# A change to a kernel

A Trainium2 kernel in Tile. Each change is traced through the code before it is run; then its result is given, and at the end why.

## The inputs

From the reference program:

~~~python
D_MODEL = 1024
BATCH = 1
SEQ = 1024
DEPTH = 2
N_MIXERS = 2
N_A_LAYERS = (DEPTH + 1) // 2
N_B_LAYERS = DEPTH // 2
HGRN_EXPAND = 128
HGRN_HEADS = D_MODEL // HGRN_EXPAND
HGRN_HEAD_K = HGRN_EXPAND
HGRN_HEAD_V = D_MODEL // HGRN_HEADS
HGRN_CHUNK = 32
CONV_WIDTH = 31
D_FF = 4 * D_MODEL
DEEPNORM_ALPHA = (2.0 * DEPTH) ** 0.25
DEEPNORM_BETA = (8.0 * DEPTH) ** -0.25
LN_EPS = 1e-5
RMS_EPS = 1e-6
GATE_EPS = 1e-6
kernel_name = "hgrn2_conformer_interleaved_deepnorm"
_drawn_inputs = setup_inputs
def setup_inputs(seed: int = 0) -> dict:
    key = jax.random.key(seed)
    ks = jax.random.split(key, 20)
    D, F, K = D_MODEL, D_FF, CONV_WIDTH
    beta = DEEPNORM_BETA
    def nrm(k, shape, scale):
        return jax.random.normal(k, shape, jnp.float32) * scale
    x = nrm(ks[0], (BATCH, SEQ, D), 1.0)
    ln_mix_g = 1.0 + nrm(ks[1], (DEPTH, D), 0.02)
    ln_mix_b = nrm(ks[2], (DEPTH, D), 0.02)
    ln_ffn_g = 1.0 + nrm(ks[3], (DEPTH, D), 0.02)
    ln_ffn_b = nrm(ks[4], (DEPTH, D), 0.02)
    ffn_w1 = nrm(ks[5], (DEPTH, D, F), D ** -0.5 * beta)
    ffn_w2 = nrm(ks[6], (DEPTH, F, D), F ** -0.5 * beta)
    col_scale = jnp.concatenate([jnp.ones((2 * D,), jnp.float32), jnp.full((D,), beta, jnp.float32),
                                 jnp.ones((D,), jnp.float32)])
    a_w_in = nrm(ks[7], (N_A_LAYERS, D, 4 * D), D ** -0.5) * col_scale
    a_lb_logits = nrm(ks[8], (N_A_LAYERS, D), 0.5)
    a_norm_g = 1.0 + nrm(ks[9], (N_A_LAYERS, D), 0.02)
    a_w_out = nrm(ks[10], (N_A_LAYERS, D, D), D ** -0.5 * beta)
    b_w_pw1 = nrm(ks[11], (N_B_LAYERS, D, 2 * D), D ** -0.5)
    b_b_pw1 = nrm(ks[12], (N_B_LAYERS, 2 * D), 0.02)
    b_w_dw = nrm(ks[13], (N_B_LAYERS, K, D), K ** -0.5)
    b_b_dw = nrm(ks[14], (N_B_LAYERS, D), 0.02)
    b_ln_g = 1.0 + nrm(ks[15], (N_B_LAYERS, D), 0.02)
    b_ln_b = nrm(ks[16], (N_B_LAYERS, D), 0.02)
    b_w_pw2 = nrm(ks[17], (N_B_LAYERS, D, D), D ** -0.5 * beta)
    b_b_pw2 = nrm(ks[18], (N_B_LAYERS, D), 0.02)
    return {"x": x, "ln_mix_g": ln_mix_g, "ln_mix_b": ln_mix_b, "ln_ffn_g": ln_ffn_g, "ln_ffn_b": ln_ffn_b,
            "ffn_w1": ffn_w1, "ffn_w2": ffn_w2,
            "a_w_in": a_w_in, "a_lb_logits": a_lb_logits, "a_norm_g": a_norm_g, "a_w_out": a_w_out,
            "b_w_pw1": b_w_pw1, "b_b_pw1": b_b_pw1, "b_w_dw": b_w_dw, "b_b_dw": b_b_dw,
            "b_ln_g": b_ln_g, "b_ln_b": b_ln_b, "b_w_pw2": b_w_pw2, "b_b_pw2": b_b_pw2}
def setup_inputs(seed=0):
    import zlib
    import numpy as np
    out = dict(_drawn_inputs(seed))
    spreads = {}
    factors = {'a_norm_g': 8.0,
     'b_b_pw1': 8.0,
     'b_b_dw': 7.133,
     'b_ln_g': 8.0,
     'b_ln_b': 8.0,
     'b_b_pw2': 4.16}
    for name, (base, spread) in spreads.items():
        noise = np.random.default_rng([zlib.crc32(name.encode()), seed]).standard_normal(out[name].shape)
        drawn = base * np.exp(spread * noise) if base else spread * noise
        out[name] = __import__('jax').numpy.asarray(drawn.astype(out[name].dtype))
    for name, factor in factors.items():
        out[name] = (out[name] * factor).astype(out[name].dtype)
    return out
~~~

## The kernel

This version passes the check below. Parts that the changes do not touch are left out, as marked.

~~~python
from contextlib import ExitStack
from math import prod
import concourse.bass as bass
import concourse.tile as tile
from concourse import mybir
from concourse.masks import make_identity
F32 = mybir.dt.float32
F32R = mybir.dt.float32r
I32 = mybir.dt.int32
AF = mybir.ActivationFunctionType
ALU = mybir.AluOpType
PSUM = bass.MemoryType.PSUM
# ... lines 13 to 15 left out
KB = D // P
H = 8
HT = 512
# ... lines 19 to 22 left out
NEAR = 2
ALPHA = 4.0 ** 0.25
# ... lines 25 to 38 left out
        self.views, self.at = list(views), 0
# ... lines 40 to 42 left out
class Slots:
    def __init__(self, nc, vector, slots, raws=None, spare=None, rate=0, when=()):
        self.nc, self.vector, self.slots, self.raws = nc, vector, slots, raws
        self.queue, self.todo, self.behind = [], [], []
        self.spare, self.rate, self.when, self.made = spare, rate, when, 0
    def plan(self, aps):
        self.todo.extend(aps)
    def split(self, slot, raw, c=slice(None)):
        self.nc.scalar.copy(out=slot[:, 0, c], in_=raw[:, c])
        self.vector.tensor_tensor(out=slot[:, 1, c], in0=raw[:, c], in1=slot[:, 0, c].bitcast(F32), op=ALU.subtract)
    def load(self, pieces=1):
        src, slot = self.todo.pop(0), self.slots()
# ... lines 55 to 60 left out
        raw = self.raws() if self.raws else slot[:, 1].bitcast(F32)
# ... lines 62 to 70 left out
    def count(self, slot):
        if self.spare:
            self.made += 1
            if self.made in self.when and self.made * self.rate // 8 > (self.made - 1) * self.rate // 8:
                self.spare(slot[:, 1, :1].bitcast(F32))
    def ahead(self, n):
        while self.todo and len(self.queue) < n:
            for _ in self.load():
                pass
    def take(self, n=1):
        self.ahead(n)
        got, self.queue = self.queue[:n], self.queue[n:]
        return got
class Forms(Slots):
    def __init__(self, nc, vector, slots, raws, sums, spare=None, rate=0, when=()):
        super().__init__(nc, vector, slots, raws, spare, rate, when)
        self.sums = sums
    def form(self, raw):
        slot = self.slots()
        self.split(slot, raw)
        self.queue.append(slot)
        self.count(slot)
    def add(self, x, y, out=None):
        out = self.sums() if out is None else out
        self.vector.tensor_tensor(out=out, in0=x, in1=y, op=ALU.add)
        return out
    def unit(self, aps, skip=0):
        a = []
        for ap in aps:
            a.append(self.raws())
            self.nc.sync.dma_start(out=a[-1], in_=ap)
        for x in a[skip:2]:
            self.form(x)
            yield
        s1 = self.add(a[2], a[3])
        s2 = self.add(s1, a[0])
        self.form(s2)
        yield
        self.form(s1)
        yield
        s2 = self.add(s2, a[1], s2)
        self.form(self.add(a[0], a[2], a[2]))
        yield
        self.form(s2)
        yield
        self.form(a[3])
        yield
    def ahead(self, n):
        while self.todo and len(self.queue) < n:
            units = self.todo[0]
            if isinstance(units[0], tuple):
                units = self.todo[0] = [self.unit(*u) for u in units]
            if all([next(u, units) is None for u in units]):
                continue
            self.todo.pop(0)
class LateForms(Forms):
    turned = True
    def unit(self, aps):
        a = []
        for ap in aps:
            a.append(self.raws())
            self.nc.sync.dma_start(out=a[-1], in_=ap)
        self.add(a[0], a[2], a[0])
        s = self.add(a[0], a[3])
        first, self.turned = self.turned, False
        if first:
            self.form(self.add(a[1], s, a[1]))
            yield
        self.form(s)
        yield
        self.form(self.add(a[2], a[3], a[2]))
        yield
        if not first:
            self.form(self.add(a[1], s, a[1]))
            yield
        self.form(a[0])
        yield
        self.form(a[3])
        yield
class Clocked:
    def __init__(self, engine, clock, cost):
        self.engine, self.clock, self.cost = engine, clock, cost
    def __getattr__(self, name):
        op = getattr(self.engine, name)
        def timed(*args, **kw):
            self.clock[0] += self.cost(name, args, kw)
            return op(*args, **kw)
        return timed
WAIT = object()
class Background:
    def __init__(self):
        self.jobs, self.pooled, self.chores = [], [], []
        self.pe, self.dve, self.pool, self.margin, self.hold = [0.0], [0.0], [0.0], 0.0, False
    def pump(self):
        now = self.pe[0] - self.margin
        while True:
            busy = False
            for jobs, clock in ((self.pooled, self.pool), (self.jobs, self.dve)):
                if jobs and clock[0] < now and not (self.hold and clock is self.pool):
                    busy |= self.step(jobs)
            if not busy:
                break
        for clock in (self.pool, self.dve):
            clock[0] = max(clock[0], now)
    @staticmethod
    def step(jobs):
        at = next(jobs[0], jobs)
        if at is jobs:
            jobs.pop(0)
        return at is not WAIT
    def flush(self, job):
        for jobs in (self.pooled, self.jobs):
            while job in jobs:
                self.step(jobs)
    def chore(self):
        if self.chores:
            self.chores.pop(0)()
    def done(self):
        while self.chores:
            self.chore()
def columns(ap):
    return prod(ap.shape[1:])
def vector_cost(name, args, kw):
    return 0.13 + columns(kw["out"] if "out" in kw else args[0]) / 900 if name != "bn_stats" else 0.65
def pool_cost(name, args, kw):
    return 0.1 + columns(kw["out"] if "out" in kw else args[0]) / 410
def tensor_cost(name, args, kw):
    return 0.013 + columns(args[0]) / 2390 if name == "matmul" else 0.112
def body(ctx, tc, d, out):
    nc = tc.nc
    cst = ctx.enter_context(tc.tile_pool(name="cst", bufs=1))
    stat = ctx.enter_context(tc.tile_pool(name="stat", bufs=4))
    dram = ctx.enter_context(tc.tile_pool(name="dram", bufs=1, space=bass.MemoryType.DRAM))
    space = ctx.enter_context(tc.tile_pool(name="space", bufs=1)).ring(KBYTES * 1024)
# ... lines 205 to 210 stand in the diff
                space.tile([P, (top - edge[0]) // 4], F32, name="gap")
            edge[0] = 0
        if at > edge[0]:
            space.tile([P, (at - edge[0]) // 4], F32, name="gap")
        edge[0] = at + (prod(shape) + 7) // 8 * 32
        return space.tile([P, *shape], dt, name=name)
    def ring(kbs, shape, name, dt=F32):
        return Ring([view(kb, shape, dt, name) for kb in kbs])
    def run(kb, n, size):
        return [kb + i * size for i in range(n)]
    def slots(kbs, name):
        return ring(kbs, (2, 1024), name, F32R)
    def raws(kbs, name="raw"):
        return ring(kbs, (1024,), name)
    def bank(ids):
        return Ring([banks[:, i] for i in ids])
    class Room:
        def __init__(self, parts, want):
            self.rings = {}
            parts = [list(p) for p in parts]
            for name, (shape, n, *dt) in sorted(want.items(), key=lambda w: -prod(w[1][0])):
                kb, at = (prod(shape) + 7) // 8 / 32, []
                for _ in range(n):
                    part = next(p for p in parts if p[1] - p[0] >= kb)
                    at.append(part[0])
                    part[0] += kb
                self.rings[name] = ring(at, shape, name, *dt)
        def __call__(self, name):
            return self.rings[name]()
    bg = Background()
    vector = Clocked(nc.vector, bg.dve, vector_cost)
    tensor = Clocked(nc.tensor, bg.pe, tensor_cost)
    pool = Clocked(nc.gpsimd, bg.pool, pool_cost)
    rings = {"mm": bank((0, 1, 2)), "aux": bank((3, 4))}
    def acc():
        return rings["mm"]()
    def aux():
        return rings["aux"]().rearrange("p (a b) -> p a b", a=NTB)
    def product(ps, parts, start=True):
        n = len(parts)
        for i, ((lh, ll), (rh, rl)) in enumerate(parts):
            tensor.matmul(ps, lh, rh, start=start and i == 0, stop=False, skip_group_check=not start)
            tensor.matmul(ps, lh, rl, start=False, stop=False, skip_group_check=not start)
            tensor.matmul(ps, ll, rh, start=False, stop=i == n - 1, skip_group_check=not start)
        bg.chore()
        bg.pump()
    def products(pss, lists):
        n = len(lists[0])
        for i in range(n):
            for ps, parts in zip(pss, lists):
                (lh, ll), (rh, rl) = parts[i]
                tensor.matmul(ps, lh, rh, start=i == 0, stop=False)
                tensor.matmul(ps, lh, rl, start=False, stop=False)
                tensor.matmul(ps, ll, rh, start=False, stop=i == n - 1)
    def two(t, *rest):
        return t[(slice(None), 0) + rest], t[(slice(None), 1) + rest]
    def narrow(w, xt):
        return [(two(w, slice(k * P, (k + 1) * P)), two(xt, k)) for k in range(KB)]
    def wide(xt, t, ws):
        return [(two(xt, k, slice(t * P, (t + 1) * P)), two(ws[k // 2], slice((k % 2) * HT, (k % 2 + 1) * HT))) for k in range(KB)]
    def half_x(kb, name):
        return view(kb, (2, KB, HT), F32R, name)
    order = ExitStack()
    order.enter_context(tc.manual_schedule(engines={getattr(mybir.EngineType, e) for e in ("PE", "Pool", "SP", "DVE", "Activation")}))
    par = cst.tile([P, NPAR], F32, name="par")
    ident = cst.tile([P, P], F32, name="ident")
    wide_t, rows = (HT,), (NTB, P)
    XF, VS, VO = {}, {}, {}
    x00, x10, x01, x11, t6 = [view(kb, (4, HT), F32, "xr") for kb in run(112, 5, 8)]
    a0, a1, a2, a3, s5 = [view(kb, (2, 1024), F32, "vr") for kb in run(152, 5, 8)]
    vd = [[dram.tile([P, NTB, HT], F32, name=f"vd{m}{n}") for n in range(2)] for m in range(2)]
    ticks, waiting = [0], []
    def later(n, job):
        if n:
            waiting.append((ticks[0] + n, job))
        else:
            job()
# ... lines 288 to 293 left out
    sums = {}
    def block_sums(name, layer, c, after=None, gap=0, adds=None):
        t = sums[name, layer, c] = dram.tile([4, P, 1024], F32, name=f"sum_{name}{layer}{c}")
        v, w = t.rearrange("a p n -> p a n"), d[name][layer, c].rearrange("a p n -> p a n")
        queue = nc.sync if after is not None else nc.gpsimd
        if adds is not None:
            def copies(rows, after):
                nc.sync.dma_start(out=t[0:4:2, rows.start, 0:1], in_=after)
                queue.dma_start(out=v[rows, 0:2], in_=w[rows, 0:4:2])
                queue.dma_start(out=v[rows, 2:4], in_=w[rows, 0:2])
            copies(slice(16, P), after)
            adds.append(lambda after: copies(slice(0, 16), after))
            adds.append(lambda after: nc.gpsimd.dma_start(out=v[:, 0:2], in_=w[:, 2:4], accum_op=ALU.add))
            for i in (2, 3):
                adds.append(lambda after, i=i: nc.gpsimd.dma_start(out=v[:, i], in_=v[:, i - 1], accum_op=ALU.add, max_dma_last_dim=4096))
            return
        if after is not None:
            nc.sync.dma_start(out=t[0:4:2, 0, 0:1], in_=after)
        queue.dma_start(out=v[:, 0:2], in_=w[:, 0:4:2])
        later(gap // 2, lambda: queue.dma_start(out=v[:, 2:4], in_=w[:, 0:2]))
# ... lines 314 to 316 left out
        for i, part in enumerate(parts):
            later((i + 1) * gap, part)
    to_sum = [(*of, c) for of in (("w2", 0), ("w2", 1)) for c in range(NFC)]
    def sum_set(of):
        name, layer, c = of
        t = sums[of] = dram.tile([4, P, 1024], F32, name=f"sum_{name}{layer}{c}")
        v, w = t.rearrange("a p n -> p a n"), d[name][layer, c].rearrange("a p n -> p a n")
        def copy(k):
            return lambda: nc.gpsimd.dma_start(out=v[:, 2 * k : 2 * k + 2], in_=w[:, 0 : 4 - 2 * k : 2 - k])
        def chained(i):
            return lambda: nc.gpsimd.dma_start(out=v[:, i], in_=v[:, i - 1], accum_op=ALU.add, max_dma_last_dim=4096)
        return [copy(0), copy(1), lambda: nc.gpsimd.dma_start(out=v[:, 0:2], in_=w[:, 2:4], accum_op=ALU.add), chained(2), chained(3)]
# ... lines 329 to 338 left out
    def sum_pieces(name, layer, c):
        t = sums[name, layer, c] = dram.tile([4, P, 1024], F32, name=f"sum_{name}{layer}{c}")
        v, w = t.rearrange("a p n -> p a n"), d[name][layer, c].rearrange("a p n -> p a n")
        def copy(i, q):
            def go(after):
                nc.sync.dma_start(out=t[i : i + 1, 0, 0:1], in_=after)
                nc.sync.dma_start(out=v[:, i], in_=w[:, q])
            return go
        def add(out, x, **kw):
            return lambda after: nc.gpsimd.dma_start(out=out, in_=x, accum_op=ALU.add, **kw)
        def chained(i):
            return add(v[:, i], v[:, i - 1], max_dma_last_dim=4096)
        return [copy(0, 0), copy(1, 2), add(v[:, 0:2], w[:, 2:4]), copy(2, 0), chained(2), copy(3, 1), chained(3)]
    def form(name, layer, c, i):
        w, t = d[name][layer, c], sums[name, layer, c]
        return {1: w[0], 2: w[1], 6: t[2], 5: t[1], 7: t[0], 3: t[3], 4: w[3]}[i]
    def cut(hi, lo, raw):
        nc.scalar.copy(out=hi, in_=raw)
        vector.tensor_tensor(out=lo, in0=raw, in1=hi.bitcast(F32), op=ALU.subtract)
    def form_x(i):
        XF[i] = view({1: 0, 2: 16, 6: 32, 5: 48, 7: 64, 3: 80, 4: 96}[i], (2, 4, HT), F32R, f"xf{i}")
    def form_v(i):
        at = {1: (80, 88), 2: (96, 104), 5: (192, 200), 6: (208, 80), 7: (192, 200), 3: (208, 184), 4: (192, 200)}[i]
        VS[i] = [view(kb, (2, 1024), F32R, "vw") for kb in at]
    def outs_v(i):
        VO[i] = [view({1: 64, 6: 144, 5: 112, 4: 136}[i] + 2 * t, wide_t, F32, "vo") for t in range(NTB)]
# ... lines 365 to 381 left out
    def v_out(i, t):
        ps = banks[:, 4 + t] if i in (2, 5, 3) else banks[:, t]
        o = VO[{1: 1, 2: 1, 6: 6, 3: 6, 5: 5, 7: 5, 4: 4}[i]][t]
        if i in (1, 6, 5):
            nc.scalar.copy(out=o, in_=ps)
# ... lines 387 to 475 left out
    free = [view(kb, wide_t, F32, "pr") for kb in run(112, 5, 2)]
    total = view(122, wide_t, F32, "total")
# ... lines 478 to 484 left out
    def make_form(wait=1):
        p, i = divmod(at_form[0], 7)
        if p == len(PAIRS):
            return
        at_form[0] += 1
        i, b, s = ORDER[i], [blocks_of.get((p, k)) for k in range(4)], fs()
        hi, lo = s[:, 0], s[:, 1]
        made.append(s)
        def plus(out, x, y):
            vector.tensor_tensor(out=out, in0=x, in1=y, op=ALU.add)
        raw = total if i == 6 else b[{1: 0, 2: 1, 5: 2, 7: 0, 3: 1, 4: 3}[i]]
        def low():
            vector.tensor_tensor(out=lo, in0=raw, in1=hi.bitcast(F32), op=ALU.subtract)
            if i == 2:
                plus(b[0], b[0], b[2])
                plus(total, b[0], b[3])
                plus(b[2], b[2], b[3])
            elif i == 6:
                plus(b[1], b[1], total)
            if i in (5, 7, 3, 4):
                free.append(raw)
                load_block()
        def high():
            nc.scalar.copy(out=hi, in_=raw)
            later(wait, low)
        high()
    level_ps, out_ps = (banks[:, k : k + 2].rearrange("p k (a b) -> p (k a) b", b=P) for k in (3, 5))
    state_ps = banks[:, 7].rearrange("p (a b) -> p a b", b=P)
    qk, gates, vts = {}, {}, {}
    def mul(o, a, b):
        vector.tensor_tensor(out=o, in0=a, in1=b, op=ALU.mult)
    def cutout(t, at, dims):
        return bass.AP(tensor=t.tensor, offset=t.offset + at, ap=[t.ap[0], *dims])
    def load_values(i, at=None):
        h, half = divmod(i, 2)
        vts[i] = vs() if at is None else at
        nc.sync.dma_start(out=vts[i], in_=vd[h // 4][half][:, :, h % 4 * P : (h % 4 + 1) * P])
    def recurrence(h):
        B = qk[h]
        Q, K = B[:, 0], B[:, 1]
        n2 = 2 * HT
        F, T = p1("f"), p1("T")
        fours = F.rearrange("p (b s) -> p b s", s=4)
        totals = {4: fours[:, :, 3]}
        at = 0
        for n in (8, 16, 32, 64, 128):
            totals[n] = T[:, at : at + n2 // n]
            at += n2 // n
        def total(n):
            t = totals[n].rearrange("p (b s) -> p s b", s=2)
            mul(totals[2 * n], t[:, 0], t[:, 1])
        def scale(n):
            nb = n2 // (2 * n)
            o, step = cutout(Q, n, [[n2 - n, 2], [2 * n, nb], [1, n]]), 4 if n == 4 else 1
            mul(o, o, cutout(totals[n], 0, [[step, 2], [2 * step, nb], [0, n]]))
        def levels(i, a, b):
            for s in range(0, n2, 32):
                c, r = divmod(s, P)
                tensor.matmul(level_ps[r : r + 32, c, 32 * i : 32 * i + 32], a[:, s : s + 32], b[:, s : s + 32], start=True, stop=True)
        def put(i):
            near = mask[:, i : i + 1, :].to_broadcast([P, 2 * NTB, 32]).bitcast(I32)
            vector.copy_predicated(blocks, near, level_ps[:, :, 32 * i : 32 * i + 32])
        def lay(r):
            nc.scalar.copy(out=A[r : r + 32, :, r : r + 32], in_=blocks[r : r + 32])
        def far(r):
            nc.scalar.copy(out=A[r : r + 32, :, r + 32 :], in_=level_ps[r : r + 32, :, r + 32 :])
        vector.tensor_scalar(out=F, in0=K, scalar1=GATE_EPS, scalar2=None, op0=ALU.max)
        later(1, lambda: nc.scalar.activation(K, K, AF.Identity, bias=qs, scale=-QSCALE))
        yield
        pairs, kpairs, kfours = F.rearrange("p (b s) -> p b s", s=2), K.rearrange("p (b s) -> p b s", s=2), K.rearrange("p (b s) -> p b s", s=4)
        mul(kpairs[:, :, 0], kpairs[:, :, 0], pairs[:, :, 1])
        mul(pairs[:, :, 1], pairs[:, :, 1], pairs[:, :, 0])
        yield
        mul(kfours[:, :, :2], kfours[:, :, :2], fours[:, :, 3:].to_broadcast([P, 2 * P, 2]))
        mul(fours[:, :, 2:], fours[:, :, 2:], fours[:, :, 1:2].to_broadcast([P, 2 * P, 2]))
        mul(Q, Q, F)
        yield
        rt, kd = p1("rt"), p1("kd")
        other, mine = [[n2 - 4, 2], [8, P], [1, 4]], [[n2 + 4, 2], [8, P], [1, 4]]
        vector.reciprocal(rt, totals[4])
        nc.scalar.copy(out=cutout(kd, 4, other), in_=cutout(B, 4, other))
        yield
        mul(cutout(kd, 0, mine), cutout(B, 0, mine), cutout(rt, 0, [[1, 2], [2, P], [0, 4]]))
        scale(4)
        yield
        total(4)
        total(8)
        yield
        levels(1, K, Q)
        levels(0, kd[:, 1], kd[:, 0])
        total(16)
        later(1, lambda: (scale(8), put(1)))
        yield
        total(32)
        later(1, lambda: put(0))
        yield
        if h == H - 1:
            load_values(2 * h, F[:, :HT].rearrange("p (a b) -> p a b", a=NTB))
        levels(2, K, Q)
        total(64)
        later(1, lambda: (scale(16), put(2)))
        yield
        for n in (32, 64):
            for s in range(0, n2, 2 * n):
                c, r = divmod(s, P)
                for q in range(0, n, 32):
                    tensor.matmul(level_ps[r + q : r + q + 32, c, r + n : r + 2 * n], K[:, s + q : s + q + 32], Q[:, s + n : s + 2 * n], start=True, stop=True)
            if n == 32:
                later(1, lambda: scale(32))
                later(2, lambda: [lay(r) for r in range(0, P, 32)])
                yield
        dec = p1("dec")
        later(1, lambda: (scale(64), vector.tensor_copy(out=dec, in_=totals[P])))
        later(2, lambda: [far(r) for r in range(0, P - 32, 32)])
        yield
        yield
        nk = 2 * NTB - 1
        for c in range(nk):
            tensor.transpose(out_ps[:, c, :], K[:, c * P : (c + 1) * P], ident)
        kt = p1("kt")
        later(1, lambda: [nc.scalar.copy(out=kt[:, c], in_=out_ps[:, c]) for c in (slice(NTB), slice(NTB, nk))])
        if h == H - 1:
            load_values(2 * h + 1, F[:, HT:].rearrange("p (a b) -> p a b", a=NTB))
        yield
        o, on = p1("o"), kt.rearrange("p a b -> p (a b)")
        ready, states = set(), [None]
        def settle(half):
            ss = stat.tile([P, 2, 4], F32, tag="ss", name="ss")
            cs = range(half * NTB, half * NTB + NTB)
            for c in cs:
                nc.scalar.activation(o[:, c], out_ps[:, c, :], AF.Square, scale=1.0 / QSCALE, accum_out=ss[:, 0, c % NTB : c % NTB + 1])
            nc.gpsimd.tensor_scalar(out=ss[:, 1], in0=ss[:, 0], scalar1=1.0 / P, scalar2=RMS_EPS, op0=ALU.mult, op1=ALU.add)
            power_m_half(ss[:, 0], ss[:, 1], 4)
            def rest():
                for c in cs:
                    nc.scalar.activation(o[:, c], out_ps[:, c, :], AF.Copy, scale=ss[:, 0, c % NTB : c % NTB + 1])
                later(1, lambda: ready.add(half))
            later(4, rest)
        def give(half):
            while half not in ready:
                tick()
            part, cs = slice(half * HT, (half + 1) * HT), slice(half * NTB, half * NTB + NTB)
            for c in range(half * NTB, half * NTB + NTB):
                tensor.transpose(out_ps[:, c, :], o[:, c], ident)
            def end():
                nc.scalar.activation(on[:, part], out_ps[:, cs].rearrange("p a b -> p (a b)"), AF.Copy, scale=nrm[:, h : h + 1])
                if h == H - 1:
                    lastly[half] = on[:, part]
                    done[h, half] = ticks[0]
                else:
                    later(2, store)
            def store():
                nc.sync.dma_start(out=od[h][half], in_=on[:, part])
                done[h, half] = ticks[0]
            later(1, end)
        def values(c):
            return vts[2 * h + c // NTB][:, c % NTB]
        def outer(cs):
# ... lines 643 to 658 left out
        later(1, lambda: chain(range(NTB)))
# ... lines 660 to 662 left out
        later(1, lambda: (chain(range(NTB, nk)), settle(0)))
        yield
        attend(range(NTB, 2 * NTB))
        later(1, lambda: (settle(1), sum_some(7)))
# ... lines 667 to 677 left out
        at = owners["at"] % 4
        owners["at"] += 1
        assert owners.get(at) not in gates, owners[at]
# ... lines 681 to 683 left out
    def silu(out, t, then):
        sg = p1("sq")
        nc.scalar.activation(sg, t, AF.Sigmoid)
        later(2, lambda: (mul(out, t, sg), then()))
    def evacuate(p, i, st, ps):
# ... lines 689 to 695 left out
        if i in (1, 6, 5):
            st[i] = take()
            nc.scalar.copy(out=st[i][0], in_=ps)
# ... lines 699 to 706 left out
        if i == 4:
# ... lines 708 to 713 left out
            later(2, lambda: (vector.scalar_tensor_tensor(out=t, in0=ps, scalar=-1.0, in1=sg, op0=ALU.mult, op1=ALU.mult), gate(t, at)()))
            return
        t, at = st[{2: 1, 7: 5, 3: 6}[i]]
# ... lines 717 to 720 left out
        if kind == "g":
            later(2, lambda: silu(t, t, gate(t, at)))
        elif m == 0:
            later(2, lambda: silu(qk[j][:, 0, part], t, lambda: None))
        else:
            later(2, lambda: gated_key(t, 1.0))
    turn_of = {"z": 0, "a": 1, "b": 2}
    def pair_product(p, i, f, st):
        ps = banks[:, st["banks"]["a" if i == 2 else "b" if i in (5, 3) else "z"]]
        for k in range(4):
# ... lines 731 to 735 left out
            if k == 3:
                later(1 if p == len(PAIRS) - 1 and i in (3, 4) else 3, lambda: evacuate(p, i, st, ps))
            slot()
    def step():
# ... lines 740 to 747 left out
        for one in list(active):
# ... lines 749 to 752 left out
            later(1 if one is not active[0] and one[2] <= 6 else 0, go)
# ... lines 754 to 761 left out
    def gate_turn():
# ... lines 763 to 769 left out
        if loaded and loaded[0][0] in gates and loaded[0][2] <= now - 9 and not chain_due:
# ... lines 771 to 776 left out
            later(2, store)
    oT, ws = [None, None], [[None] * 4, [None] * 4]
    def part_in(hi, lo, src):
        nc.scalar.copy(out=hi, in_=src)
        later(2, lambda: vector.tensor_tensor(out=lo, in0=src, in1=hi.bitcast(F32), op=ALU.subtract))
    staged = {}
    def fetch(n, kb):
        for i in range(4):
            staged[n, i] = view(kb + 4 * i, (1024,), F32, "raw")
            nc.sync.dma_start(out=staged[n, i], in_=d["wout"][n, i])
    def split_w(n, i, kb):
        ws[n][i] = view(kb, (2, 1024), F32R, "w")
        part_in(ws[n][i][:, 0], ws[n][i][:, 1], staged[n, i])
    def heads_in(half, a, b, kb):
        staged[half] = staged.get(half) or [view(kb + 4 * i, (2, HT), F32, "back") for i in range(3)]
# ... lines 792 to 803 left out
    def last_in(h, half, u):
        g = gates.pop((h, half))
        mul(u, u, g)
        later(1, lambda: part_in(oT[half][0][:, 0, h], oT[half][0][:, 1, h], u))
    def seam():
# ... lines 809 to 818 left out
        for n, job in plan:
            later(n, job)
# ... lines 821 to 824 left out
    fs.views.append(view(160, (2, HT), F32R, "fs"))
    two_t, chunks = (2 * HT,), (2 * NTB, P)
    p1 = Room(
        ((144, 152), (164, 172), (136, 144), (172, KBYTES)),
        {
            "qk": ((2, 2 * HT), 3), "kd": ((2, 2 * HT), 1), "at": (chunks, 1), "f": (two_t, 1), "o": (chunks, 1), "T": ((2 * P,), 1), "kt": (chunks, 1), "t": (wide_t, 4),
# ... lines 831 to 843 left out
    for p, (kind, j) in enumerate(PAIRS):
# ... lines 845 to 851 left out
        for i in ORDER:
# ... lines 853 to 857 left out
            later(2, make_form)
            if (p, ORDER.index(i)) in ((0, 1), (1, 0), (1, 6)):
                block_sums(*first.pop(0), gap=12)
        if kind == "q":
            later(4, lambda j=j: recs.append(j))
# ... lines 863 to 877 left out
    def split(hi, lo, ps, scale=None):
        if scale is None:
            nc.scalar.copy(out=hi, in_=ps)
# ... lines 881 to 884 left out
    def vec(kb, name, layer):
        t = view(kb, (D,), F32, name)
        nc.sync.dma_start(out=t, in_=d[name][layer].partition_broadcast(P))
        return t
    def gain(kb, name, layer):
        return vec(kb, f"{name}_g", layer), vec(kb + 4, f"{name}_b", layer)
# ... lines 891 to 932 left out
    ahead = [("wpw1", (j, i)) for j in range(KB) for i in (1, 0)] + [("wpw2", (n, k)) for n in range(2) for k in range(4)] + [("w1", (i,)) for i in range(4 * NEAR)] + [("w1q", (1, c, i)) for c in range(NEAR, NEAR + 3) for i in range(2)]
# ... lines 934 to 947 left out
    y = [view(160 + 16 * h, (NTB, D), F32, "y") for h in range(2)][::-1]
# ... lines 949 to 951 left out
    late_x = {4: view(212, (4, HT), F32, "x4")}
    early = [Slots(nc, vector, slots((204,), "fw"), raws((0,))), Slots(nc, vector, slots((112, 120), "fw"), raws((96, 100)))]
    early.append(Slots(nc, vector, slots((144,), "fw"), raws((152,))))
    xf = {i: view(kb, (2, 4, HT), F32R, f"x1f{i}") for i, kb in ((6, 0), (5, 16), (3, 32), (1, 64), (2, 80), (7, 96), (4, 128))}
# ... lines 956 to 961 left out
    def of(x, t, i=slice(None)):
# ... lines 963 to 984 left out
    def x1_second(t):
        s, pt = spot(t, 1), turned(y[1][:, t, :], 4)
        minus_both(s, temp[t], pt)
        nc.scalar.copy(out=of(late_x[3], t), in_=pt)
# ... lines 989 to 993 left out
    def x1_late(i, k):
        nc.gpsimd.tensor_copy(out=xf[i][:, 0, k, :1], in_=fw.queue[0][:, 1, :1].bitcast(F32))
        split(xf[i][:, 0, k : k + 2], xf[i][:, 1, k : k + 2], late_x[i][:, k : k + 2])
    def x1_block(half, t):
# ... lines 998 to 1002 left out
        if t == 0:
            bg.done()
            late_x.update({i: view(kb, (4, HT), F32, "xl") for i, kb in ((7, 176), (3, 184))})
        if t < NTB - 1:
            bg.chores += [lambda: x1_first(t), lambda: x1_second(t)]
    for half in range(2):
        for t, n in early_out + ((0, 1), (1, 1), (3, 0), (2, 1), (3, 1)) if half == 0 else [(t, n) for t in range(NTB) for n in range(2)]:
# ... lines 1010 to 1014 left out
            if n == 1:
                if half == 1 and t == 0:
                    early[0].ahead(1)
# ... lines 1018 to 1020 left out
    for e in early[1:]:
        e.ahead(2)
# ... lines 1023 to 1025 left out
    class Up:
        def __init__(self):
            self.layer, self.xf, self.turned = 0, xf, None
            self.zs, self.ws = bank((0, 1, 2, 5)), bank((6, 7))
            self.c = ring(run(56, 4, 2), wide_t, "c")
            self.hr = ring(run(168, 2, 8), (2, 2, HT), "hr")
            self.t = ring(run(184, 4, 2), (2, 256), "ht")
# ... lines 1033 to 1042 left out
        def form(self, c, i, f, copies=None, late=False):
            u = self.of.setdefault(c, {})
            opens, turned = (1, 2, 3 if c == self.turned else 5), c == self.turned
            for q in range(2):
# ... lines 1047 to 1053 left out
                if i in (1, 6, opens[2]):
                    t = u[i, q] = (copies or self.c)()
                    nc.scalar.copy(out=t, in_=ps)
# ... lines 1057 to 1081 left out
    class LateUp(Up):
        def __init__(self, xs):
# ... lines 1084 to 1087 left out
            self.t = ring(run(112, 4, 2), (2, 256), "ht")
# ... lines 1089 to 1097 left out
        def begin(self, c):
            u = self.of[c]
            for q in range(2):
                u["z", q] = self.zs()
                nc.scalar.copy(out=u["z", q], in_=u["p"][:, q])
    def soon(c, w, st, xs):
# ... lines 1104 to 1106 left out
        for i in (1, 2):
            (f,) = w.take(1)
            for q, ps in enumerate(pss):
                product(ps, [(two(f, slice((q * 4 + k) * P, (q * 4 + k + 1) * P)), two(xs[i], k)) for k in range(4)], i == 1)
                if i == 1:
                    nc.scalar.copy(out=v[:, q, 0], in_=ps)
# ... lines 1113 to 1116 left out
            w.ahead(3)
        nc.sync.dma_start(out=ha[c].rearrange("p (a n) -> p a n", n=256), in_=hr)
    def up_half(layer, c, half, w, st, xt, then=()):
# ... lines 1120 to 1123 left out
        for j in range(4):
# ... lines 1125 to 1127 left out
            w.ahead(3)
# ... lines 1129 to 1141 left out
            store(layer, c, i, None, src)
    def plan_down(layer, fw, fh):
        fw.plan([form("w2", layer, c, i) for i in ORDER for c in range(NFC)])
        fh.plan([hf[layer][c][i] for i in ORDER for c in range(NFC)])
    def down_all(y, fw, fh, after, then, first):
        z, w = [banks[:, gi] for gi in range(4)], [banks[:, 4 + gi] for gi in range(4)]
        place = {1: (0, 0, ALU.add), 2: (0, 0, ALU.add), 6: (0, 1, ALU.add), 5: (1, 1, ALU.subtract), 7: (1, 1, ALU.subtract)}
        place.update({3: (0, 1, ALU.add), 4: (1, 0, ALU.subtract)})
        def one(gi, i, f, h, start=False):
            half, tb = divmod(gi, 2)
            def tok(q):
                return slice(q * HT + half * 256 + tb * P, q * HT + half * 256 + (tb + 1) * P)
            parts = [(two(hp, tok(q)), two(fp, slice(q * HT, (q + 1) * HT))) for fp, hp in zip(f, h) for q in range(2)]
            product((w if i in (2, 5, 3) else z)[gi], parts, start)
        def into(gi, i):
            half, tb = divmod(gi, 2)
            m, n, op = place[i]
            yv, ps = y[half][:, n * 2 + tb, m * HT : (m + 1) * HT], (w if i in (2, 5, 3) else z)[gi]
            if i in (1, 6, 5, 4):
                vector.scalar_tensor_tensor(out=yv, in0=yv, scalar=ALPHA, in1=ps, op0=ALU.mult, op1=op)
            else:
                vector.tensor_tensor(out=yv, in0=yv, in1=ps, op=op)
        for i in ORDER:
            for c in range(NFC if i != 4 else 2):
                f, h = fw.take(), fh.take()
                if (i, c) in first:
                    first[i, c](f[0][:, 1, :1].bitcast(F32))
                fw.ahead(4)
                fh.ahead(4)
                for gi in range(4):
                    one(gi, i, f, h, c == 0 and i in (1, 2, 5))
                    if c == NFC - 1:
                        into(gi, i)
            if i == 3:
                if then:
                    bp2[0] = vec(216, "b_pw2", 0)
                rings["aux"] = bank((4, 5))
                rows = [lambda gi=gi: after(gi // 2, 2 + gi % 2) for gi in range(4)]
                for _ in range(2 if then else 4):
                    rows.pop(0)()
        f, h = fw.take(NFC - 2), fh.take(NFC - 2)
        for gi in range(4):
            for c in range(0, NFC - 2, 2):
                one(gi, 4, f[c : c + 2], h[c : c + 2])
            into(gi, 4)
            if gi == 0:
                rings["aux"] = bank((0, 4))
            if gi == 1 and then:
                then()
            end = after(gi // 2, gi % 2)
            if gi == 1:
                while rows:
                    rows.pop(0)()
            if end:
                end()
    hold, staged = [], []
    def spare(after, late_cast=False):
        if not hold:
            return
        slot, raw = hold
        now = stat.tile([P, 2, 4], F32, tag="ss", name="ss")[:, 0, :1]
        nc.vector.tensor_copy(out=now, in_=after)
        if staged:
            key = staged.pop()
            if late_cast:
                nc.gpsimd.tensor_copy(out=slot[:, 0, :1], in_=now)
            nc.scalar.copy(out=slot[:, 0].bitcast(F32R), in_=raw)
            vector.tensor_tensor(out=slot[:, 1].bitcast(F32R), in0=raw, in1=slot[:, 0], op=ALU.subtract)
            ready[key] = tuple(dram.tile([P, 1024], F32, name=f"ready{len(ready)}_{i}") for i in range(2))
            for i in range(2):
                nc.sync.dma_start(out=ready[key][i], in_=slot[:, i])
        if ahead:
            name, at = ahead.pop(0)
# ... lines 1215 to 1229 stand in the diff
    up.ws = bank((6, 7, 3, 4))
    summing = []
    for c in range(NFC):
        for i in ORDER[2 if c < 2 else 0 :]:
            (f,) = fw.take(1)
            fw.ahead(3)
            if (c, i) == (0, 7):
                bg.done()
            up.form(c, i, f)
            if summing:
                summing.pop(0)(f[:1, 1, :1].bitcast(F32))
        if c in (0, 2):
            summing += sum_pieces(*to_sum.pop(0))
        if c == 0:
            up.settle(1)
            hold += [view(208, (2, 1024), F32, "spare"), view(216, (1024,), F32, "next")]
    y = [view(32 + 16 * h, (NTB, D), F32, "y") for h in range(2)]
    fw = Slots(nc, vector, slots([112, 120, 144, 152, 128, 136, 168], "dw"), raws([192, 196, 200, 204, 160, 164], "dr"), spare, 6, range(10, 50))
    fh = Slots(nc, vector, slots([0, 8, 16, 24, 96, 104, 176], "dh"))
    g, b = gain(184, "ln_ffn", 0)
    def residual(after, which):
        for half, t in which:
            nc.gpsimd.tensor_copy(out=y[half][:, t, :1], in_=after)
            nc.sync.dma_start(out=y[half][:, t, :], in_=kept[half][t])
    every = [(half, t) for half in range(2) for t in range(NTB)]
    xa, xb = half_x(64, "xa"), half_x(112, "xb")
    x2T, sT, x3T = [xa, xb], [xa, xb], [xa, None]
    def to_conv(half, t):
        def normed():
            if half == 0 and t % 2:
                norm(y[half][:, t, :], g, b)
            else:
                act_norm(y[half][:, t, :], g, b, (wa if half else fw).raws(), x2T[0][:, 1, KB - 1, 2 * P - 1 : 2 * P].bitcast(F32) if half else None)
            if half == 1 or t < 2:
                keep(half, t, y[half][:, t, :])
        def turned():
            turn(y[half][:, t, :], x2T[half], t, 0, KB)
            if half == 0 and t > 1:
                yt = y[half][:, t, :]
                vector.scalar_tensor_tensor(out=yt, in0=yt, scalar=ALPHA, in1=bp2[0], op0=ALU.mult, op1=ALU.add)
                keep(half, t, yt)
        if half == 0:
            normed()
        else:
            bg.chores.append(normed)
        bg.chores.append(turned)
    wa = Slots(nc, vector, slots([192, 200, 208, 96, 104, 176], "wa"), raws(run(20, 3, 4)))
    steps = [(w[:-1], int(w[-1])) for w in SEQ.split()]
    def plan_conv():
        for op, i in steps:
            if op in ("P0", "P1"):
                wa.plan([ready["wpw1", (i, 1)], ready["wpw1", (i, 0)]])
            elif op == "S":
                wa.plan([ready["wpw2", (n, k)] for n in range(2) for k in range(4)])
            elif op[0] == "U":
                wa.plan([ready.get(("w1", (4 * i + j,)), d["w1"][4 * i + j]) for j in range(4)])
            elif op == "E":
                wa.plan([ready.get(("w1q", (1, i, j)), d["w1q"][1, i, j]) for j in range(2)])
        wa.ahead(2)
    plan_down(0, fw, fh)
    down_all(y, fw, fh, to_conv, plan_conv, {(1, 2): lambda after: residual(after, every)})
    assert not ahead and not staged
    nc.sync.dma_start(out=sm[:, :2], in_=d["lmix"])
    rings["mm"] = bank((1, 5, 2, 6))
    stA = {"hr": ring(run(0, 2, 8), (8, 256), "ha"), "r": ring(run(16, 2, 2), wide_t, "r")}
    big = Room(((144, 176), (216, 220)), {"u": ((PAD + HT,), 6), "r": (wide_t, 2), "cb": (wide_t, 4), "prod": (wide_t, 3), "z": (wide_t, 2), "halo": ((KB, PAD), 1)})
    cvs = bank((3, 7))
    halo = big("halo")
    ct = [view(32 + 16 * h, (NTB, D), F32, "y") for h in range(2)]
    cs, conv, pooled, late = [None, None], [], [], []
    taken, turned, gate, normed = [0], [0], [None, [], None], [0]
    def pointwise(half, j):
        wG, wA = wa.take(2)
        pg, pa = acc(), acc()
        product(pg, narrow(wG, x2T[half]))
        product(pa, narrow(wA, x2T[half]))
        wa.ahead(3)
# ... lines 1307 to 1313 left out
        else:
            nc.scalar.copy(out=u[:, :PAD], in_=halo[:, j, :])
        vector.scalar_tensor_tensor(out=u[:, PAD:], in0=pa, scalar=par[:, BPW1 + j : BPW1 + j + 1], in1=sg, op0=ALU.add, op1=ALU.mult)
        if half == 0:
            nc.scalar.copy(out=halo[:, j, :], in_=u[:, HT:])
        sums = {}
        pooled.append(convolve_pool(half, j, u, sums))
        conv.append(convolve(half, j, u, sums, pooled[-1]))
# ... lines 1322 to 1325 left out
    def convolve_pool(half, j, u, sums):
# ... lines 1327 to 1329 left out
        sums["cb"] = cb = big("cb")
# ... lines 1331 to 1333 left out
        for k in range(TAPS - NPOOL[half], TAPS):
            first = k == TAPS - NPOOL[half]
            tp = cb if first else big("prod")
# ... lines 1337 to 1340 left out
    def convolve(half, j, u, sums, other):
# ... lines 1342 to 1353 left out
        bg.flush(other)
        cb = sums["cb"]
        vector.tensor_tensor(out=cb, in0=ca, in1=cb, op=ALU.add)
        yield
        def back():
# ... lines 1359 to 1361 left out
            nc.scalar.copy(out=ct[half][:, :, j * P : (j + 1) * P], in_=pt)
# ... lines 1363 to 1412 left out
    def second(half):
        y = rest[half]
        bp = view(184, (D,), F32, "b_pw2")
# ... lines 1416 to 1437 left out
        for n, t in ((n, t) for n in range(2) for t in range(NTB)):
            if t == 0:
                w = wa.take(4)
                wa.ahead(2)
# ... lines 1442 to 1444 left out
            if n == 0 and (half == 1 or t < 2):
# ... lines 1446 to 1448 left out
                ahead = vector.scalar_tensor_tensor(out=yv, in0=yv, scalar=ALPHA, in1=bp[:, HT:], op0=ALU.mult, op1=ALU.add)
                if half == 1:
                    behind(ahead, gated[half])
# ... lines 1452 to 1465 left out
    def late_forms():
        a, x = x3T
        s7, x6 = {}, view(48, (2, 4, HT), F32R, "xf6")
# ... lines 1469 to 1505 left out
    for op, i in steps:
# ... lines 1507 to 1521 left out
        elif op == "UA":
            if i == 0:
                residual_of(1, view(32, (NTB, D), F32, "y"))
# ... lines 1525 to 1529 left out
        elif op == "UB":
            if i == 0:
                wa.raws = None
                wa.slots = slots((192, 200, 208, 96), "wa")
                stB = {"hr": ring(run(0, 2, 16), (8, 2, 256), "hb"), "r": ring(run(128, 2, 2), wide_t, "r"), "t": ring(run(112, 4, 4), (2, 2, 256), "ht")}
                xs, sevenths, last_form = late_forms()
            if i == NEAR - 1:
                bg.done()
                lf = LateForms(nc, vector, slots((104, 200, 208, 96, 192), "fw"), raws((176, 180, 184, 188)), raws((44,), "sum"))
                lf.todo = [[(blocks("w1q", 1, c),)] for c in range(NEAR, NFC)]
                lf.ahead(1)
# ... lines 1541 to 1547 left out
                up_half(1, i, 1, wa, stB, x3T[1], (lambda: None, lambda: lf.ahead(2), lambda: lf.ahead(3), begin))
            else:
                up_half(1, i, 1, wa, stB, x3T[1])
        else:
# ... lines 1552 to 1555 left out
            for k in LATER if i > NEAR else (3, 6, 5, 7, 4):
                (f,) = lf.take(1)
                lf.ahead(3)
                up.form(i, k, f)
                if i == NFC - 1 and k == 6:
                    fw = Slots(nc, vector, slots([48, 104, 200, 208, 144, 152, 160], "dw"), raws([40, 176, 180, 44, 140, 136], "dr"))
                    fh = Slots(nc, vector, slots([56, 32, 0, 8, 64, 72, 80], "dh"))
                    plan_down(1, fw, fh)
                if i == NFC - 1 and k in (6, 5):
                    fw.ahead(1 if k == 6 else 2)
                    fh.ahead(1 if k == 6 else 2)
    y = [view(kb, (NTB, D), F32, "y") for kb in (88, 112)]
    g, b = gain(184, "ln_ffn", 1)
    junk = view(216, (1024,), F32, "junk")
# ... lines 1570 to 1584 left out
    def back(after, n):
        residual(after, every[2 * n : 2 * n + 2])
# ... lines 1587 to 1591 left out
    hooks = {(1, 1 + n): lambda after, n=n: back(after, n) for n in range(NTB)}
    hooks.update({(1, c): lambda after, ts=ts: [scaled(t) for t in ts] for c, ts in ((5, (0,)), (6, (1, 2)), (7, (3,)))})
    hooks[2, 1] = lambda after: [add(after[:2]) for add in adds]
    down_all(y, fw, fh, last_norm, None, hooks)
def _layout(inputs):
    import numpy as np
# ... lines 1598 to 1638 left out
def kernel(**inputs):
    import concourse.bacc as _bacc
    from concourse.bass_utils import run_bass_kernel_spmd as _run
    nc = _bacc.Bacc("TRN2", target_bir_lowering=False, num_devices=1, dynamic_dma_scratch_size=1024)
    arrays, aps = {}, {}
    for name, a in _layout(inputs).items():
        arrays[f"in_{name}_dram"] = a
        aps[name] = nc.dram_tensor(f"in_{name}_dram", a.shape, mybir.dt.from_np(a.dtype), kind="ExternalInput").ap()
# ... lines 1647 to 1651 left out
~~~

## The check

Each version is built for the chip and then run in the instruction-level simulator with its race detector on. The run must end, and the outputs must be finite and agree with the reference within bounds. A version can fail by a data race, a semaphore race, a deadlock, NaN or inf, wrong values, a read of memory that it has not written, or a refusal by the build. The simulator fills memory that was never written with NaN and refuses most reads of bytes that still belong to an earlier tile. Tile gives a tile its slot at its first write; tiles of one tag take their slots in the order in which the code first writes them, while other ready work may be reordered; a deadlock over slots is found when the kernel is built.

## Change 1, to the kernel above

~~~diff
--- before.py
+++ after.py
@@ -205,6 +205,8 @@
     banks = ctx.enter_context(tc.tile_pool(name="ps", bufs=1, space=PSUM)).tile([P, 8, HT], F32, name="ps")
     edge = [0]
     def view(kb, shape, dt=F32, name="t"):
+        import sys as _s; f=_s._getframe(1);
+        print('view',kb,kb+prod(shape)*4/1024,name,f.f_lineno, f.f_back.f_lineno)
         at, top = int(kb * 1024), KBYTES * 1024
         if at < edge[0]:
             if edge[0] < top:
@@ -1215,15 +1217,17 @@
             nc.gpsimd.tensor_copy(out=raw[:, :1], in_=now)
             nc.sync.dma_start(out=raw, in_=d[name][at])
             staged.append((name, at))
-    fw = Forms(nc, vector, slots((112, 120, 48, 144, 152), "fw"), raws(run(192, 4, 4)), raws(run(160, 2, 4), "sum"), lambda after: spare(after, True), 3, range(44))
+    fw = Forms(nc, vector, slots((112, 120, 48, 144, 152), "fw"), raws(run(192, 4, 4)), raws((212, 216), "sum"), lambda after: spare(after, True), 3, range(44))
     fw.todo = [[(blocks("w1q", 0, c), 2 if c < 2 else 0)] for c in range(NFC)]
     up = Up()
     bg.chores += [lambda: None, lambda: x1_first(NTB - 1), lambda: x1_second(NTB - 1)] + [lambda: None] * 3
     bg.chores += [lambda i=i, k=k: x1_late(i, k) for i in (7, 3, 4) for k in (0, 2)]
     up.form(0, 1, early[0].take(1)[0])
     up.form(0, 2, early[1].take(1)[0], late=True)
+    fw.ahead(1)
+    print("SUMS")
+    fw.sums = raws(run(160, 2, 4), "sum")
     up.form(1, 1, early[1].take(1)[0], ring((208, 210), wide_t, "c1"))
-    fw.ahead(1)
     up.form(1, 2, early[2].take(1)[0], late=True)
     up.settle(0)
     fw.ahead(3)
~~~

### Trace

1. Hunk by hunk.
- `view` gains a `sys` import and a `print`. No instruction, tile or semaphore is touched.
- `fw = Forms(...)` now takes its sum ring from `raws((212, 216), "sum")` in place of `run(160, 2, 4)`. Two SBUF views of 4 KiB per partition move to 212–216 and 216–220 KiB.
- `fw.ahead(1)` moves from after `up.form(1, 1, ...)` to before it. After the moved call, `fw.sums` is rebound to a fresh ring at 160 and 164 KiB.

2. The print. `_s._getframe(1)` is the caller of `view`, and `f.f_back` is one frame further out. `view` is called inside `body` or a helper, and `body` takes `ctx`, so a caller exists above it. This is only Python output at build time.

3. Does 212 and 216 fit? `raws` makes `(1024,)` F32 views: 1024 × 4 = 4096 bytes. The last ends at 220 KiB. The passing code has `view(216, (1024,), F32, "next")` ending at the same byte, so the limit is not exceeded.

4. Who owns 212–220 at that moment? The line `late_x = {4: view(212, (4, HT), F32, "x4")}` gives 4 × 512 × 4 = 8192 bytes, so 212–220 KiB. It covers both new sum views exactly. The question is whether x4 is finished with before the sums are first written.

5. Readers of x4. `x1_late(i, k)` does `split(xf[i][:, 0, k : k + 2], ..., late_x[i][:, k : k + 2])`, and it is queued by `bg.chores += [lambda i=i, k=k: x1_late(i, k) for i in (7, 3, 4) for k in (0, 2)]`. The printed `late_x.update` replaces only keys 7 and 3. So the last two chores of six read x4.

6. When those chores run. `product` calls `bg.chore()` once. The queue holds six entries first: an empty one, `x1_first(3)`, `x1_second(3)` and three empty ones. `up.form` loops `for q in range(2)`; its product line is left out, but one product per q matches `ps` being copied per q. Forms (0, 1) and (0, 2) then pop four entries, fewer still if older chores remain. Six more `x1_late` entries follow. A check on the count: forms (0,1), (0,2), (1,1), (1,2), (0,6), (0,5) give 12 pops, equal to 6 + 6, and `bg.done()` stands just before form (0, 7). Thus at the moved `fw.ahead(1)` all six `x1_late` calls are still unissued.

7. What `fw.ahead(1)` issues. For c = 0 the unit has skip 2, so `a[2:2]` is empty. Four loads go into 192, 196, 200 and 204. Then `s1 = self.add(a[2], a[3])` takes the view at 212 and `s2 = self.add(s1, a[0])` takes 216; both are DVE writes. `self.form(s2)` splits s2 into the first slot, which becomes `fw.queue[0]`.

8. The wait. The write of s1 is the first write of the tile at 212, so it needs x4 released, and that release follows all of x4's accessors, including `x1_late(4, 0)` and `x1_late(4, 2)`. Those include a DVE subtract that, by the left-out-in-part `split`, goes with the printed ACT copy of x4.

9. Could the reads nevertheless go first? `x1_late` begins with `nc.gpsimd.tensor_copy(out=xf[i][:, 0, k, :1], in_=fw.queue[0][:, 1, :1].bitcast(F32))`, whose output the split then overwrites. It reads a slot formed by `fw`. The earliest slot is formed from s2, which needs s1. So x4's last read depends on a form, the form depends on s1, and s1 depends on x4's release. The circle does not even need queue order.

10. The other places. At the moved call y[1] at 160–176 no longer matters to the first sums. The rebound ring at 160 is first written at `self.form(self.add(a[0], a[2], a[2]))`'s neighbours only through `out`, so c = 0 needs no further sum view; the first write comes with c = 1, after `x1_second(3)` was popped third. Ring "c1" at 208–212 starts after the raw at 204–208 ends and overlaps neither sum. The raw at 204 lies over early[0]'s slot at 204–212, which form (0, 1) has already taken, so that release is behind the call.

11. Forecast. The places in steps 2, 3 and 10 close. The sum views laid over x4 do not: the first add waits for a release that lies behind itself, on every schedule. The builder, which looks for slot deadlocks, is expected to find the cycle before any simulation, ahead of any wrong read of x4.

Verdict before the run: it deadlocks (chance of passing: 4 in 100).

### Result

The version deadlocked.

~~~text
DeadlockException: Deadlock detected!
Tile dr_7203 (needed by I-7252, InstDMACopy from kernel.py::67) is waiting for a slot of tag 'ring_66_272' of pool 'space' (bufs=1); live tiles on the bytes of that tag's free slots: raw_5048.
Tile dr_7204 (needed by I-7255, InstDMACopy from kernel.py::67) is waiting for a slot of tag 'ring_66_273' of pool 'space' (bufs=1); live tiles on the bytes of that tag's free slots: raw_5049.
Tile dr_7201 (needed by I-7243, InstDMACopy from kernel.py::67) is waiting for a slot of tag 'ring_66_270' of pool 'space' (bufs=1); live tiles on the bytes of that tag's free slots: raw_5046.
Tile sum_5051 (needed by I-5140, InstTensorTensor from kernel.py::157) is waiting for a slot of tag 'ring_66_229' of pool 'space' (bufs=1); live tiles on the bytes of that tag's free slots: x4_4482.
Tile dr_7202 (needed by I-7249, InstDMACopy from kernel.py::67) is waiting for a slot of tag 'ring_66_271' of pool 'space' (bufs=1); live tiles on the bytes of that tag's free slots: raw_5047.
Tile hr_5060 (needed by I-5212, InstActivation from kernel.py::1038) is waiting for a slot of tag 'ring_66_238' of pool 'space' (bufs=1); live tiles on the bytes of that tag's free slots: xl_4787.
If tiles on the same bytes must be live at the same time, give one of them other bytes, for example with offset= or a larger ring window.
  line 1652, in kernel: with tile.TileContext(nc, schedule_with_timeline_sim=True) as tc, ExitStack() as ctx:
~~~

## Trying a fix

Step 9 already found this cycle: `sum_5051` of I-5140 waits for `x4_4482`, whose last readers are `x1_late(4, 0)` and `x1_late(4, 2)`. The line `raws((212, 216), "sum")` set it off. The repair supplies bytes whose last reader is already issued: 160 and 164.

~~~diff
--- before.py
+++ after.py
@@ -1218,5 +1218,5 @@
             nc.sync.dma_start(out=raw, in_=d[name][at])
             staged.append((name, at))
-    fw = Forms(nc, vector, slots((112, 120, 48, 144, 152), "fw"), raws(run(192, 4, 4)), raws((212, 216), "sum"), lambda after: spare(after, True), 3, range(44))
+    fw = Forms(nc, vector, slots((112, 120, 48, 144, 152), "fw"), raws(run(192, 4, 4)), raws(run(160, 2, 4), "sum"), lambda after: spare(after, True), 3, range(44))
     fw.todo = [[(blocks("w1q", 0, c), 2 if c < 2 else 0)] for c in range(NFC)]
     up = Up()
@@ -1227,5 +1227,4 @@
     fw.ahead(1)
     print("SUMS")
-    fw.sums = raws(run(160, 2, 4), "sum")
     up.form(1, 1, early[1].take(1)[0], ring((208, 210), wide_t, "c1"))
     up.form(1, 2, early[2].take(1)[0], late=True)
~~~

The early `fw.ahead(1)` stays. Its sums at 160 to 168 wait only for `y[1]`, whose last chore `x1_second(NTB - 1)` is likely popped third, during form (0, 2). The first `fw` slot at 112 needs that form's products issued, as they should be. `x1_late` then finds its form and releases x4. The risk is a left-out line behind `late=True` that pops fewer chores or defers a read of `y[1]`; the original order had two more pops as margin. Chance of passing: 82 in 100.

The patched version passed the check.

The passing run confirms that the sums at 160 and 164 free the early `fw.ahead(1)`, which is kept; it does not show which bytes or pops gave the margin, and the patched version was not run on a chip. The patch cures the fault. It gives up separate bytes for the first sums and the rebinding of `fw.sums`. That the last reader of 160 and 164 "is already issued" was a guess at left-out lines of `up.form`.

## Why change 1 failed

The rule is that a tile gets its slot at its first write, and that a first write on overlapping bytes waits for the last use of the tile written there earlier. The first half stands in the check's text. Before the change, the sums lay at 160 and 164, off the bytes of x4, so no sum waited for `x1_late`, and the first form could be made before those chores asked for it.

On a chip. The build stops while the instructions are being ordered, so no program exists and nothing reaches a chip.

The trace in hindsight. The forecast was right, and steps 4, 8 and 9 decided it. Step 10's "c = 0 needs no further sum view" holds: `s1` and `s2` are both taken before the unit's first yield, and `self.add(a[0], a[2], a[2])` and `s2 = self.add(s2, a[1], s2)` pass their own outputs. Step 9's "The circle does not even need queue order" is not shown by its argument for any slot after the first. Step 6's pops rested on left-out lines of `up.form`. The patched version passed with `fw.ahead(1)` still early, so the move alone was not the fault. It uses one ring at 160 throughout, so the rebinding after the moved call stays untested.

To carry over. When scratch views are moved onto bytes of a tile that is still to be read, check whether any of that tile's remaining readers stands behind work that waits for the scratch, by a dependency or by the order of its engine's queue; here the last ones did.
